# A change to a kernel

A Trainium2 kernel in Tile. Each change is traced through the code before it is run; then its result is given, and at the end why.

## The inputs

From the reference program:

~~~python
D_MODEL = 1024
BATCH = 1
SEQ = 256
DEPTH = 2
CHUNK = 64
N_MIXERS = 2
N_CONV_LAYERS = (DEPTH + 1) // 2
N_RET_LAYERS = DEPTH // 2
CONV_WIDTH = 31
RET_HEADS = 4
RET_QK_DIM = D_MODEL
RET_V_DIM = 2 * D_MODEL
RET_HEAD_QK = RET_QK_DIM // RET_HEADS
RET_HEAD_V = RET_V_DIM // RET_HEADS
ROPE_BASE = 10000.0
N_GROUPS = 4
EXPERTS_PER_GROUP = 8
N_EXPERTS = N_GROUPS * EXPERTS_PER_GROUP
TOP_K_IN_GROUP = 2
EXPERT_FF = D_MODEL // 2
DEEPNORM_ALPHA = (2.0 * DEPTH) ** 0.25
DEEPNORM_BETA = (8.0 * DEPTH) ** -0.25
LN_EPS = 1e-5
kernel_name = "hybrid_conv_retention_hmoe_deepnorm"
_drawn_inputs = setup_inputs
def setup_inputs(seed: int = 0) -> dict:
    key = jax.random.key(seed)
    ks = jax.random.split(key, 26)
    D, F = D_MODEL, EXPERT_FF
    nrm = jax.random.normal
    f32 = jnp.float32
    x = nrm(ks[0], (BATCH, SEQ, D), f32)
    offset = jax.random.randint(ks[1], (BATCH, 1), 0, 4096, dtype=jnp.int32)
    positions = (offset + jnp.arange(SEQ, dtype=jnp.int32)[None, :]).astype(jnp.int32)
    Lc, Lr = N_CONV_LAYERS, N_RET_LAYERS
    return {
        "x": x,
        "positions": positions,
        "conv_w_pw1": nrm(ks[2], (Lc, D, 2 * D), f32) * D ** -0.5,
        "conv_b_pw1": nrm(ks[3], (Lc, 2 * D), f32) * 0.02,
        "conv_w_dw": nrm(ks[4], (Lc, CONV_WIDTH, D), f32) * CONV_WIDTH ** -0.5,
        "conv_b_dw": nrm(ks[5], (Lc, D), f32) * 0.02,
        "conv_ln_g": 1.0 + 0.05 * nrm(ks[6], (Lc, D), f32),
        "conv_ln_b": nrm(ks[7], (Lc, D), f32) * 0.02,
        "conv_w_pw2": nrm(ks[8], (Lc, D, D), f32) * D ** -0.5 * DEEPNORM_BETA,
        "conv_b_pw2": nrm(ks[9], (Lc, D), f32) * 0.02,
        "ret_w_qkvg": nrm(ks[10], (Lr, D, 2 * RET_QK_DIM + 2 * RET_V_DIM), f32) * D ** -0.5,
        "ret_gn_g": 1.0 + 0.05 * nrm(ks[11], (Lr, RET_V_DIM), f32),
        "ret_gn_b": nrm(ks[12], (Lr, RET_V_DIM), f32) * 0.02,
        "ret_w_o": nrm(ks[13], (Lr, RET_V_DIM, D), f32) * RET_V_DIM ** -0.5 * DEEPNORM_BETA,
        "ln1_g": 1.0 + 0.05 * nrm(ks[14], (DEPTH, D), f32),
        "ln1_b": nrm(ks[15], (DEPTH, D), f32) * 0.02,
        "ln2_g": 1.0 + 0.05 * nrm(ks[16], (DEPTH, D), f32),
        "ln2_b": nrm(ks[17], (DEPTH, D), f32) * 0.02,
        "moe_w_grp": nrm(ks[18], (DEPTH, D, N_GROUPS), f32) * D ** -0.5,
        "moe_b_grp": nrm(ks[19], (DEPTH, N_GROUPS), f32) * 0.01,
        "moe_w_route": nrm(ks[20], (DEPTH, D, N_EXPERTS), f32) * D ** -0.5,
        "moe_b_route": nrm(ks[21], (DEPTH, N_EXPERTS), f32) * 0.01,
        "moe_w_gate": nrm(ks[22], (DEPTH, N_EXPERTS, D, F), f32) * D ** -0.5,
        "moe_w_up": nrm(ks[23], (DEPTH, N_EXPERTS, D, F), f32) * D ** -0.5,
        "moe_w_down": nrm(ks[24], (DEPTH, N_EXPERTS, F, D), f32) * F ** -0.5 * DEEPNORM_BETA,
    }
def setup_inputs(seed=0):
    import zlib
    import numpy as np
    out = dict(_drawn_inputs(seed))
    spreads = {}
    factors = {'conv_b_pw1': 5.773,
     'conv_b_dw': 4.317,
     'conv_ln_g': 3.234,
     'conv_ln_b': 6.319,
     'conv_b_pw2': 3.246,
     'ret_gn_g': 4.44,
     'ret_gn_b': 8.0,
     'moe_b_grp': 8.0,
     'moe_b_route': 6.7}
    for name, (base, spread) in spreads.items():
        noise = np.random.default_rng([zlib.crc32(name.encode()), seed]).standard_normal(out[name].shape)
        drawn = base * np.exp(spread * noise) if base else spread * noise
        out[name] = __import__('jax').numpy.asarray(drawn.astype(out[name].dtype))
    for name, factor in factors.items():
        out[name] = (out[name] * factor).astype(out[name].dtype)
    return out
~~~

## The kernel

This version passes the check below. Parts that the changes do not touch are left out, as marked.

~~~python
import math
from collections import deque
from contextlib import ExitStack
import concourse.bass as bass
import concourse.tile as tile
from concourse import mybir
from concourse.masks import make_identity
from concourse._compat import with_exitstack
F32 = mybir.dt.float32
F32R = mybir.dt.float32r
BF = mybir.dt.bfloat16
I32 = mybir.dt.int32
AF = mybir.ActivationFunctionType
OP = mybir.AluOpType
AX = mybir.AxisListType
P = 128
D = 1024
T = 256
KT = 8
DEPTH = 2
NE = 32
FF = 512
CAP = 64
CW = 31
NH = 4
VD = 2048
ALPHA = (2.0 * DEPTH) ** 0.25
EPS = 1e-5
RING = 12
# ... lines 30 to 36 stand in the diff
YB = 2
TAPS_PE = [2, 2, 2, 2, 2, 2, 2, 14]
TAPS_POOL = [11, 12, 11, 8, 12, 11, 12, 7]
NCC = 262
GT = 5
DG = 2
RW = 2 * DEPTH * KT
GATED_AT = 12
DKN = 384
RET_ORDER = [4, 0, 1, 2, 3, 5, 6, 7, 8, 9, 10, 11]
class Weights:
    def __init__(self, nc, ringp, splitp, pieces):
        self.nc, self.ringp, self.splitp, self.pieces = nc, ringp, splitp, pieces
        self.loaded = 0
        self.tiles, self.parts = {}, {}
        self.order = [2 * i + j for i, (_, sp) in enumerate(pieces) if sp for j in range(2)]
        self.nsplit = 0
        self.nused = 0
        self.at = 0
        self.between = []
        self.stop = len(pieces)
    def load(self, n=1):
        for _ in range(n):
            if self.loaded == len(self.pieces):
                return
            src = self.pieces[self.loaded][0]
            t = self.ringp.tile([P, 2048], F32, tag="ring", name=f"w{self.loaded}")
            if isinstance(src, list):
                v = t.rearrange("p (g a b) -> p g a b", g=2, b=P)
                for g in range(2):
                    self.nc.sync.dma_start(v[:, g], src[g])
                    if self.between:
                        self.between.pop(0)()
            else:
                v = t.rearrange("p (a b) -> p a b", a=src.shape[1])
                self.nc.sync.dma_start(v, src)
            self.tiles[self.loaded] = v
            self.loaded += 1
    def ahead(self, n, pool=False):
        while self.nsplit - self.nused < n and self.nsplit < len(self.order):
            u = self.order[self.nsplit]
            i, j = divmod(u, 2)
            if i >= min(self.loaded, self.stop):
                return
            w = self.tiles[i][:, 2 * j:2 * j + 2]
            hi = self.splitp.tile([P, 2, 512], F32R, tag="hi", name=f"h{u}")
            lo = self.splitp.tile([P, 2, 512], F32R, tag="lo", name=f"l{u}")
            self.nc.scalar.activation(hi, w, AF.Copy)
            (self.nc.gpsimd if pool else self.nc.vector).tensor_tensor(lo, w, hi.bitcast(F32), op=OP.subtract)
            self.parts[u] = (hi, lo)
            self.nsplit += 1
            if j:
                self.tiles.pop(i)
                self.load()
    def half(self):
        u = self.order[self.nused]
        self.nused += 1
        self.at = u // 2 + 1
        return self.parts.pop(u)
    def take(self):
        i = self.at
        self.at += 1
        return self.tiles.pop(i)
# ... lines 100 to 103 left out
def trunk(ctx, tc, a, out):
    nc = tc.nc
    ET = mybir.EngineType
    V, S, G, PE = nc.vector, nc.scalar, nc.gpsimd, nc.tensor
    ctx.enter_context(tc.manual_schedule(engines={ET.PE, ET.Activation, ET.DVE, ET.Pool}))
    consts = ctx.enter_context(tc.tile_pool(name="consts", bufs=1))
    ringp = ctx.enter_context(tc.tile_pool(name="ring", bufs=RING))
    splitp = ctx.enter_context(tc.tile_pool(name="split", bufs=SPLIT))
    small = ctx.enter_context(tc.tile_pool(name="small", bufs=2))
    handp = ctx.enter_context(tc.tile_pool(name="hand", bufs=4))
    psum = ctx.enter_context(tc.tile_pool(name="psum", bufs=2, space=bass.MemoryType.PSUM))
    def acc1(name):
        return psum.tile([P, 512], F32, tag="acc", name=name, bufs=4)
    def hand(name, dt):
        return handp.tile([P, 4, T], dt, tag="hd", name=name)
    def sm1(name, dt=F32):
        return psum.tile([P, 512], dt, tag="sm", name=name, bufs=4)
    pieces = []
    pw1 = a["conv_w_pw1"][0].rearrange("(k p) f -> p k f", p=P)
    for c in range(KT):
        pieces.append(([pw1[:, :, g * D + c * P:g * D + c * P + P] for g in (1, 0)], False))
    pieces += col_pieces(a["conv_w_pw2"][0], [0, 1, 0, 1], [0, 0, 1, 1], True)
    plan = {}
    def planned(e, q, *steps):
        plan.setdefault((e, q), []).extend(steps)
# ... lines 129 to 160 stand in the diff
        wd = a["moe_w_down"][L].rearrange("e (p k) f -> e p k f", k=4)
# ... lines 162 to 169 stand in the diff
        return o
    pieces += moe_pieces(0)
    ends = [len(pieces)]
    pieces += col_pieces(a["ret_w_qkvg"][0], [c for c in RET_ORDER for _ in range(2)], [0, 1] * 12, True)
    pieces += col_pieces(a["ret_w_o"][0], [0, 1] * 4, [0, 0, 1, 1, 2, 2, 3, 3], True)
    pieces += moe_pieces(1)
    ends.append(len(pieces))
    W = Weights(nc, ringp, splitp, pieces)
    cur = consts.tile([P, 2, D], F32, name="cur")
    cstk = ExitStack()
    cp = cstk.enter_context(tc.tile_pool(name="conv", bufs=1))
    pt = cp.tile([P, KT, 36], F32, name="pt")
    S.dma_start(pt, a["conv_par"])
    xT = cp.tile([P, KT, T], F32, tag="xTt", name="xT")
    def load_x(q):
        nc.sync.dma_start(xT[:, 4 * q:4 * q + 4], a["xT"][:, 4 * q:4 * q + 4])
    load_x(0)
    W.between.append(lambda: load_x(1))
    W.load(3)
    for tt in range(2):
# ... lines 190 to 199 left out
    iota1 = cc[:, 1:257]
    slot = cc[:, 257:258]
    invf = cc[:, 258:259]
    part = cc[:, 259:260]
    W.load(RING - 3)
    onesb = consts.tile([P, P], BF, name="onesb")
    V.memset(onesb, 1.0)
    def warm(n, after=None):
        if not n:
            return
        ps = sm1("warm").rearrange("p (a b) -> p a b", a=4)
        if after is not None:
            PE.matmul(ps[:, 0, 0:1], onesf, after[:, 0:1], start=True, stop=True)
        for _ in range(n):
            PE.matmul(ps, onesb, onesb[:, None, :].to_broadcast([P, 4, P]), start=True, stop=True)
    warm(WARM[0])
    ident = consts.tile([P, P], F32, name="ident")
    make_identity(nc, ident)
    identb = consts.tile([P, P], BF, name="identb")
    G.tensor_copy(identb, ident)
# ... lines 220 to 230 left out
    def row_bcast(src, n):
        return bass.AP(tensor=src.tensor, offset=src.offset, ap=[[0, P], [1, n]])
    def spread_rows(L, o):
        for n in range(4):
            ps = sm1(f"row{L}{n}")
            for k in range(4):
                q = L * 2 * KT + n * 4 + k
                PE.matmul(ps[:, k * P:(k + 1) * P], ident[:RW, q:q + 1].to_broadcast([RW, P]), lnr, start=True, stop=True)
            S.activation(o[:, n * 512:(n + 1) * 512], ps, AF.Copy)
    def layer_stats(tt, halves, name):
# ... lines 241 to 246 left out
        S.activation(std, mv[:, 1:2], AF.Sqrt, bias=epsc)
        return mv, std
    def layer_norm(tt, halves, g, b, st):
        mv, std = st
        r = small.tile([P, 1], F32, tag="rst", name=f"r{tt}")
        for n in range(2):
            hs = slice(n * 512, (n + 1) * 512)
            V.scalar_tensor_tensor(cur[:, tt, hs], halves[n], mv[:, 0:1], g[n], op0=OP.subtract, op1=OP.mult)
            if n == 0:
                V.reciprocal(r, std)
        for n in range(2):
            hs = slice(n * 512, (n + 1) * 512)
            V.scalar_tensor_tensor(cur[:, tt, hs], cur[:, tt, hs], r, b[n], op0=OP.mult, op1=OP.add)
    def preload(f):
        t = small.tile([P, 1], F32, tag="pre", name="pre")
        S.activation(t, epsc, f)
    def transposes(tt, evac):
        v = cur[:, tt].rearrange("t (k p) -> t k p", p=P)
        for q in range(2):
            ps = sm1(f"tr{tt}{q}").rearrange("p (a b) -> p a b", a=4)
            for k in range(4):
                PE.transpose(ps[:, k], v[:, q * 4 + k], ident)
            evac(ps, tt, q)
    def rotary_tables():
        ra, rb = hand("rota", F32), hand("rotb", F32)
        pi = ra[:, 0:2].rearrange("p a t -> p (a t)").bitcast(I32).rearrange("p (t two) -> p t two", two=2)
        src = a["positions"][0]
        nc.gpsimd.dma_start(pi, bass.AP(tensor=src.tensor, offset=src.offset, ap=[[0, P], [1, T]]).bitcast(I32).rearrange("p (t two) -> p t two", two=2))
        ang = ra[:, 2]
        G.tensor_copy(ang, pi[:, :, 0])
        G.tensor_scalar(ang, ang, invf, None, op0=OP.mult)
# ... lines 278 to 289 left out
        def rnd(o, i, m):
            G.tensor_scalar(o, i, m, None, op0=OP.add)
            G.tensor_scalar(o, o, m, None, op0=OP.subtract)
        def sub(part, c):
            G.tensor_scalar(tmp, part, c, None, op0=OP.mult)
            G.tensor_tensor(ang, ang, tmp, op=OP.subtract)
        G.tensor_scalar(k, ang, 1.0 / two_pi, None, op0=OP.mult)
# ... lines 297 to 306 left out
        G.tensor_scalar(k, ang, 1.0 / two_pi, None, op0=OP.mult)
# ... lines 308 to 312 left out
        def finish():
            S.activation(sinT, ang, AF.Sin)
            S.activation(tmp, ang, AF.Abs)
            S.activation(cosT, tmp, AF.Sin, bias=hpi, scale=-1.0)
        return finish
    mark = {}
    def conv(front):
# ... lines 320 to 328 left out
        stat = sm1("stat")
# ... lines 330 to 334 left out
        def diags(c):
            n = TAPS_PE[c]
            dgs[c] = cp.tile([P, n, P], F32, tag=f"dg{n}", bufs=DG if n < 6 else 1, name=f"dg{c}")
            for k in range(n):
                if c < 4 or c == KT - 1:
                    V.tensor_scalar(dgs[c][:, k], ident, pt[:, c, k:k + 1], None, op0=OP.mult)
                else:
                    S.activation(dgs[c][:, k], ident, AF.Copy, scale=pt[:, c, k:k + 1])
        def pointwise(c):
            w = W.take()
            ps = sm1(f"pw1_{c}").rearrange("p (a b) -> p a b", a=2)
# ... lines 346 to 350 left out
            W.load()
            pws[c] = ps
        def sigmoid(c):
            sg = cp.tile([P, T], F32, tag="sg", name=f"sg{c}", bufs=2)
            S.activation(sg, pws[c][:, 1], AF.Sigmoid, bias=pt[:, c, 35:36])
            return sg
        def gated(c, sg):
            ps = pws.pop(c)
            V.scalar_tensor_tensor(h[:, c, CW - 1:], ps[:, 0], pt[:, c, 34:35], sg, op0=OP.add, op1=OP.mult)
        def pe_taps(c):
            sums[c] = (acc1(f"dwa{c}"), acc1(f"dwb{c}"))
# ... lines 362 to 365 left out
        def side_taps(c, lo, hi):
            for k in list(taps(c)[1])[lo:hi]:
                src, wk = tap(c, k)
                if c not in gps:
                    gps[c] = cp.tile([P, T], F32, tag="gp", name=f"gp{c}", bufs=2)
                    S.activation(gps[c], src, AF.Identity, bias=pt[:, c, 31:32], scale=wk)
                else:
                    t = cp.tile([P, T], F32, tag="gt", name=f"gt{c}_{k}", bufs=GT)
                    S.activation(t, src, AF.Copy, scale=wk)
                    G.tensor_tensor(gps[c], gps[c], t, op=OP.add)
        def main_taps(c, lo, hi):
            for i, k in list(enumerate(taps(c)[2]))[lo:hi]:
                src, wk = tap(c, k)
                o = sums[c][1 if i < 2 else 1 - i % 2][:, :T]
                if i:
                    V.scalar_tensor_tensor(o, src, wk, o, op0=OP.mult, op1=OP.add)
                elif c > 1:
                    V.scalar_tensor_tensor(o, src, wk, shift, op0=OP.mult, op1=OP.add)
                else:
                    V.tensor_scalar(o, src, wk, None, op0=OP.mult)
        def merge(c, part):
            V.tensor_tensor(cv[:, c], sums[c][1 - part][:, :T], cv[:, c] if part else gps[c], op=OP.add)
        def square(c):
            sqs[c] = cp.tile([P, T], F32, tag="sq", name=f"sq{c}", bufs=2)
            S.activation(sqs[c], cv[:, c], AF.Square)
        def stats(c):
            for tt in range(2):
                for i, src in enumerate((cv[:, c], sqs[c])):
                    at = tt * 2 + i
                    PE.matmul(stat[:, at:at + 1], src[:, tt * P:(tt + 1) * P], onesf[:, 0:1],
                              start=c == 0 and at == 0, stop=c == KT - 1, skip_group_check=True)
        def residual(tt):
            for n in range(2):
                PE.matmul(accs[tt][n], ident, cur[:, tt, n * 512:(n + 1) * 512], start=True, stop=False)
# ... lines 400 to 403 left out
        for c in range(KT):
# ... lines 405 to 412 left out
            if c == 1:
                ps = sm1("shiftp")
# ... lines 415 to 439 left out
        W.ahead(4, pool=True)
# ... lines 441 to 488 left out
    def norms(accs, lg, lb, name, front, ahead=2):
# ... lines 490 to 492 left out
        W.ahead(ahead, pool=True)
# ... lines 494 to 504 left out
    def project(sh, sl, nk, accs, before=None, fresh=None):
        def mm(w, kq, j, n, tts, ks):
            hi, lo = w
# ... lines 508 to 516 left out
        both = range(2)
# ... lines 518 to 576 left out
    def retention(front):
# ... lines 578 to 582 left out
        with tc.tile_pool(name="ret", bufs=1) as rp:
            for tt in range(2):
                G.tensor_scalar(cur[:, tt], cur[:, tt], ALPHA, None, op0=OP.mult)
            def t4(name, dt=F32):
                return rp.tile([P, 2, 512], dt, tag="t4", bufs=T4, name=name)
# ... lines 588 to 592 left out
            def load_gn(h):
                gns[h] = rp.tile([P, 2, 512], F32, tag="gn", name=f"gn{h}")
                hs = slice(h * 512, (h + 1) * 512)
                nc.sync.dma_start(gns[h][:, 0], row_bcast(a["ret_gn_g"][0, hs], 512))
                nc.sync.dma_start(gns[h][:, 1], row_bcast(a["ret_gn_b"][0, hs], 512))
            def qk_chunk(c):
                ps = [acc1(f"qk{c}{i}").rearrange("p (b t) -> p b t", b=2) for i in range(2)]
                for j in range(4):
                    hi, lo = W.half()
                    for k in range(2):
                        kt = j * 2 + k
                        for ct in range(4):
                            cs = slice(ct * P, (ct + 1) * P)
                            o = ps[ct // 2][:, ct % 2]
                            PE.matmul(o, hi[:, k, cs], xh(kt), start=kt == 0 and ct % 2 == 0, stop=False,
                                      skip_group_check=True)
                            PE.matmul(o, hi[:, k, cs], xl(kt), start=False, stop=False, skip_group_check=True)
                            PE.matmul(o, lo[:, k, cs], xh(kt), start=False, stop=kt == KT - 1, skip_group_check=True)
                    W.ahead(4)
                for i in range(2):
                    v, o = ps[i], qk[(c % 2) * 2 + i][:, c // 2 * 2:c // 2 * 2 + 2]
                    t1 = rp.tile([P, 2, T], F32, tag="on", bufs=2, name=f"ro{c}{i}")
                    V.tensor_tensor(o, v, cosT[:, None, :].to_broadcast([P, 2, T]), op=OP.mult)
                    V.tensor_tensor(t1, v, sinT[:, None, :].to_broadcast([P, 2, T]), op=OP.mult)
                    G.tensor_tensor(o[:, 0], o[:, 0], t1[:, 1], op=OP.subtract)
                    G.tensor_tensor(o[:, 1], o[:, 1], t1[:, 0], op=OP.add)
            def vg_half(ps, half):
                for j in range(2):
                    hi, lo = W.half()
                    for k in range(2):
                        kt = half * 4 + j * 2 + k
                        for tt in range(2):
                            ts = slice(tt * P, (tt + 1) * P)
                            PE.matmul(ps[tt], xh(kt)[:, ts], hi[:, k], start=kt == 0, stop=False)
                            PE.matmul(ps[tt], xh(kt)[:, ts], lo[:, k], start=False, stop=False)
                            PE.matmul(ps[tt], xl(kt)[:, ts], hi[:, k], start=False, stop=kt == KT - 1)
                    W.ahead(4)
            def scores(h):
                p = rp.tile([P, DKN], F32, tag="pT", name=f"pT{h}")
                ps = sm1(f"sc{h}")
# ... lines 633 to 637 left out
                V.tensor_tensor(p, ps[:, :DKN], dms[h], op=OP.mult)
# ... lines 639 to 641 left out
            def attend(h, p):
                gg[h] = t4(f"gg{h}")
                for it in range(2):
                    po = sm1(f"o{h}{it}")
# ... lines 646 to 653 left out
                    S.activation(std, mv[:, 1:2], AF.Sqrt, bias=epsc)
                    o = gg[h][:, it]
                    V.scalar_tensor_tensor(o, po, mv[:, 0:1], gns[h][:, 0], op0=OP.subtract, op1=OP.mult)
                    r = small.tile([P, 1], F32, tag="rst", name=f"or{h}{it}")
                    V.reciprocal(r, std)
                    V.scalar_tensor_tensor(o, o, r, gns[h][:, 1], op0=OP.mult, op1=OP.add)
                if h + 1 < NH:
                    load_gn(h + 1)
            def gate(h, ps):
                for tt in range(2):
                    sg = rp.tile([P, 512], F32, tag="on", bufs=2, name=f"sg{h}{tt}")
                    S.activation(sg, ps[tt], AF.Silu)
                    V.tensor_tensor(gg[h][:, tt], gg[h][:, tt], sg, op=OP.mult)
            def y_tiles(h):
                yh[h], yl[h] = [t4(f"y{p}{h}", F32R).rearrange("p a (b t) -> p (a b) t", t=T) for p in "hl"]
                for tt in range(2):
                    ps = sm1(f"yt{h}{tt}").rearrange("p (a b) -> p a b", a=4)
                    for k in range(4):
                        PE.transpose(ps[:, k], gg[h][:, tt, k * P:(k + 1) * P], ident)
                    ts = slice(tt * P, (tt + 1) * P)
                    S.activation(yh[h][:, :, ts], ps, AF.Copy)
# ... lines 675 to 678 left out
            for tt in range(2):
                S.activation(vv[0][:, tt], mark["v0"][tt], AF.Copy)
# ... lines 681 to 683 left out
            for c in range(5, 12):
                ps = [acc1(f"vg{c}{tt}") for tt in range(2)]
                vg_half(ps, 0)
                if 0 <= c - 6 < NH:
                    attend(c - 6, p.pop(c - 6))
# ... lines 689 to 693 left out
                if c < 8:
                    vv[c - 4] = t4(f"vv{c - 4}")
                    for tt in range(2):
                        S.activation(vv[c - 4][:, tt], ps[tt], AF.Copy)
# ... lines 698 to 702 left out
            accs = [[acc1(f"wo_{tt}{n}") for n in range(2)] for tt in range(2)]
            for n in range(2):
                PE.matmul(accs[1][n], ident, cur[:, 1, n * 512:(n + 1) * 512], start=True, stop=False)
# ... lines 706 to 710 left out
            for n in range(2):
                V.tensor_tensor(rows[n], accs[0][n], rows[n], op=OP.add)
            norms([rows, accs[1]], cut(lg), cut(lb), "lnr", front)
    def moe_front(L):
        xT = []
        def evac(ps, tt, q):
# ... lines 717 to 719 left out
            else:
                S.activation(o, ps, AF.Copy)
        def front(tt):
            if tt == 0:
                xT.extend(hand(f"xr{L}{q}", F32) for q in range(2))
                mark["lg"] = sm1("lg")[:, 0:72].rearrange("p (a b) -> p a b", a=2)
            lgp = mark["lg"]
            PE.matmul(lgp[:, tt], onesf[0:1, :], brt[0:1, L], start=True, stop=False, skip_group_check=True)
            transposes(tt, evac)
            ts = slice(tt * P, (tt + 1) * P)
            for kt in range(KT):
                PE.matmul(lgp[:, tt], xT[kt // 4][:, kt % 4, ts], wrt[:, L, kt], start=False, stop=kt == KT - 1,
                          skip_group_check=True)
        return front
    def moe(L, next_front):
        lgp = mark["lg"]
        with tc.tile_pool(name=f"moe{L}", bufs=1) as mp:
            x1h = mp.tile([P, 2, KT, P], F32R, tag="x1h", name="x1h")
            x1l = mp.tile([P, 2, KT, P], F32R, name="x1l")
            comb = mp.tile([P, 2, NE], F32, name="comb")
            posm = mp.tile([P, 2, NE], F32, name="posm")
            posT = mp.tile([NE, T], BF, name="posT")
            flag = mp.tile([1, 1], I32, name="flag")
            with tc.tile_pool(name=f"exp{L}", bufs=1) as ep:
                for tt in range(2):
                    v = cur[:, tt].rearrange("t (p k) -> t p k", k=KT)
                    hv = x1h[:, tt].rearrange("t k p -> t p k")
                    lv = x1l[:, tt].rearrange("t k p -> t p k")
                    S.activation(hv, v, AF.Copy)
                    G.tensor_tensor(lv, v, hv.bitcast(F32), op=OP.subtract)
                route(L, ep, lgp, comb, posm, posT, flag)
                fin = experts(L, mp, ep, x1h, x1l, comb, posm, posT, flag)
                norms([fin[0], fin[1]], *mark["ln2"], f"lnm{L}", next_front(), 4)
    def route(L, ep, lg, comb, posm, posT, flag):
        space = ep.tile([P, 1024], F32, tag="gl", name=f"route{L}")
# ... lines 755 to 761 left out
        def t2b():
            return words(NE).bitcast(BF).rearrange("p (a b) -> p a b", a=2)
        def bc(x, n):
            return x[:, :, None].to_broadcast([P, 2, n])
        def first_max(x, n, is_first=OP.is_equal):
# ... lines 767 to 770 left out
            V.tensor_tensor(eq, x, bc(m, n), op=OP.is_equal)
            V.scalar_tensor_tensor(eq, eq, -64.0, iota[:, None, :n].to_broadcast([P, 2, n]), op0=OP.mult, op1=OP.add)
# ... lines 773 to 779 left out
        V.scalar_tensor_tensor(me.rearrange("p t (g e) -> p t g e", g=4),
                               goh[:, :, :, None].to_broadcast([P, 2, 4, 8]), -1.0e30,
                               lg[:, :, 4:36].rearrange("p t (g e) -> p t g e", g=4), op0=OP.mult, op1=OP.add)
        gs = t2(4)
        V.tensor_tensor(gs, lg[:, :, 0:4], bc(gm, 4), op=OP.subtract)
        S.activation(gs, gs, AF.Exp)
        m1, oh1 = first_max(me, 32)
        V.scalar_tensor_tensor(me, oh1, -2.0e30, me, op0=OP.mult, op1=OP.add)
        m2, oh2 = first_max(me, 32)
        mb = t2b()
        V.tensor_tensor(mb, oh1, oh2, op=OP.add)
        mask = t2(32)
        V.tensor_tensor(mask, oh1, oh2, op=OP.add)
        pp = sm1("pos")[:, 0:64].rearrange("p (a b) -> p a b", a=2)
# ... lines 794 to 796 left out
        V.tensor_tensor(m2, m2, m1, op=OP.subtract)
        ex = t2(1)
        S.activation(ex, m2, AF.Exp)
        V.scalar_tensor_tensor(posm, pp, 1.0, mask, op0=OP.add, op1=OP.mult)
        def rest():
            pg = t2(1)
            V.tensor_reduce(pg, gs, op=OP.add, axis=AX.X)
            g1 = t2(1)
            V.scalar_tensor_tensor(g1, ex, 1.0, pg, op0=OP.add, op1=OP.mult)
            V.reciprocal(g1, g1)
            V.tensor_tensor(ex, ex, g1, op=OP.mult)
            V.tensor_tensor(oh1, oh1, bc(g1, 32), op=OP.mult)
            V.tensor_tensor(oh2, oh2, bc(ex, 32), op=OP.mult)
            V.tensor_tensor(comb, oh1, oh2, op=OP.add)
            posb = t2b()
            V.tensor_copy(posb, posm)
            over = t2b()
            V.tensor_scalar(over, posm, CAP + 1.0, None, op0=OP.is_ge)
            def turned():
                pt = sm1("posT", BF)
                for tt in range(2):
                    PE.transpose(pt[:NE, tt * P:(tt + 1) * P], posb[:, tt], identb)
                fp = sm1("flag")
                PE.matmul(fp[:1, 0:64], onesb[:, 0:1], over.rearrange("p a b -> p (a b)"), start=True, stop=True)
                V.tensor_copy(posT, pt[:NE, :T])
                ff = words(1)[:1]
                V.tensor_reduce(ff, fp[:1, 0:64], op=OP.add, axis=AX.X)
                V.tensor_copy(flag, ff)
# ... lines 825 to 886 stand in the diff
                gsl[pr] = ep.tile([P, 1], F32, tag="gsl", name=f"gsl{pr}", bufs=2)
                for j in range(2):
                    js = slice(j * CAP, (j + 1) * CAP)
                    V.tensor_copy(gsl[pr][js], gp[js, j:j + 1])
        def down(es, kt):
            pr = es[0] // 2
            if pr not in ys:
                ys[pr] = [acc1(f"y{pr}{n}") for n in range(2)]
            if kt % 2 == 0:
                for e in es:
                    wds[e] = W.take()
            for n in range(2):
                for e in es:
                    j = e % 2
                    PE.matmul(ys[pr][n][j * CAP:(j + 1) * CAP], hs[e][:, kt], wds[e][:, kt % 2, n * 512:(n + 1) * 512],
                              start=kt == 0, stop=kt == 3)
            if kt % 2:
                W.load(len(es))
        def places(pr):
            sp = sm1(f"sp{pr}")
            for j in range(2):
                e = 2 * pr + j
                PE.matmul(sp[j * CAP:(j + 1) * CAP, :T], identb[:NE, e:e + 1].to_broadcast([NE, CAP]), posT,
                          start=True, stop=True)
            s0[pr] = ep.tile([P, T], F32R, tag="s0", name=f"s0{pr}", bufs=2)
            V.tensor_scalar(s0[pr], sp[:, :T], slot, None, op0=OP.is_equal)
        def parts(pr):
            g = gsl[pr]
            yh, yl = [hand(f"y{p}{pr}", F32R).rearrange("p a t -> p (a t)").rearrange("p (n c) -> p n c", n=2) for p in "hl"]
            for n in range(2):
                S.activation(yh[:, n], ys[pr][n], AF.Copy, scale=g)
                V.scalar_tensor_tensor(yl[:, n], ys[pr][n], g, yh[:, n].bitcast(F32), op0=OP.mult, op1=OP.subtract)
            ys[pr] = (yh, yl)
        def scatter(pr, on=None):
            for tt in range(2):
                for n in range(2):
                    held = on and tt in on
                    ps = on[tt][n] if held else sm1(f"sc{pr}{tt}{n}")
                    for i in range(2):
                        PE.matmul(ps, s0[pr][:, tt * P:(tt + 1) * P], ys[pr][i][:, n], start=not held and i == 0,
                                  stop=i == 1 and (pr == NE // 2 - 1 or not held))
                    if not held:
                        o = halves(tt)[n]
                        V.tensor_tensor(o, ps, o, op=OP.add)
        def begin(tt):
            fin[tt] = [sm1(f"fin{tt}{n}") for n in range(2)]
            for n in range(2):
                PE.matmul(fin[tt][n], ident, halves(tt)[n], start=True, stop=False)
        def run(e, q):
            for what, *step in plan.get((e, q), ()):
                if what == "down":
                    down(*step)
                elif what == "turn":
                    turn(*step)
                elif what == "begin":
                    begin(*step)
                elif what == "parts":
                    places(*step)
                    parts(*step)
                else:
                    scatter(*step, fin)
        fin = {}
        W.stop = ends[L]
        one_hots(0)
# ... lines 951 to 992 stand in the diff
        W.stop = len(pieces)
        W.ahead(AH, pool=True)
        scatter(p, fin)
# ... lines 996 to 1013 stand in the diff
                ps = sm1(f"og{r}").rearrange("p (k c) -> p k c", k=KT)
                for kt in range(KT):
                    for i in range(4):
                        nc.tensor.matmul(ps[:, kt], x32[i // 2][:, i % 2, kt], o[:, i % 2], start=i == 0, stop=i == 3)
                nc.vector.tensor_copy(xg, ps)
# ... lines 1019 to 1025 stand in the diff
                    nc.tensor.transpose(pt[:CAP, tt * P:(tt + 1) * P], o[:, tt], ident)
                s = row[:CAP]
                nc.vector.tensor_copy(s, pt[:CAP, :T])
# ... lines 1029 to 1035 stand in the diff
                nc.scalar.activation(sg, gu[0][:CAP], AF.Silu)
                h = mid[0][:, 512:1024].rearrange("s (k p) -> s k p", k=4)
                nc.vector.scalar_tensor_tensor(h.rearrange("s k p -> s p k"), sg.rearrange("s (p k) -> s p k", k=4), g,
                                               gu[1][:CAP].rearrange("s (p k) -> s p k", k=4),
                                               op0=OP.mult, op1=OP.mult)
# ... lines 1041 to 1052 stand in the diff
                for n in range(2):
                    nc.vector.tensor_copy(ysb[:, n], y[n][:CAP])
                for tt in range(2):
                    for n in range(2):
                        ps = sm1(f"os{r}{tt}{n}")
                        nc.tensor.matmul(ps, s[:, tt * P:(tt + 1) * P], ysb[:, n], start=True, stop=True)
                        c = cur[:, tt, n * 512:(n + 1) * 512]
                        nc.vector.tensor_tensor(c, ps, c, op=OP.add)
    def out_front():
        def front(tt):
            for n in range(2):
                nc.sync.dma_start(out[0, tt * P:(tt + 1) * P, n * 512:(n + 1) * 512], halves(tt)[n])
        return front
    conv(moe_front(0))
    moe(0, ret_front)
    retention(moe_front(1))
    moe(1, out_front)
def _constants():
    import numpy as np
    cc = np.zeros((P, NCC), np.float32)
    cc[:, 0:257] = np.arange(257)[None, :]
    cc[:, 257] = np.arange(P) % CAP + 1
# ... lines 1075 to 1117 left out
~~~

## The check

Each version is built for the chip and then run in the instruction-level simulator with its race detector on. The run must end, and the outputs must be finite and agree with the reference within bounds. A version can fail by a data race, a semaphore race, a deadlock, NaN or inf, wrong values, a read of memory that it has not written, or a refusal by the build. The simulator fills memory that was never written with NaN and refuses most reads of bytes that still belong to an earlier tile. Tile gives a tile its slot at its first write; tiles of one tag take their slots in the order in which the code first writes them, while other ready work may be reordered; a deadlock over slots is found when the kernel is built.

## Change 1, to the kernel above

~~~diff
--- before.py
+++ after.py
@@ -30,7 +30,6 @@
 OVER_AT = 22
 T4 = 9
 SPLIT = 4
-PAIRED = 14
 AH = 2
 ROWS_AT = (29, 0)
 WARM = [11, 8, 8, 0, 2, 0, 2, 3]
@@ -129,32 +128,16 @@
     for p in range(NE // 2):
         e, both = 2 * p + 2, (2 * p, 2 * p + 1)
         planned(e - 1, 0, ("turn", e - 2))
-        if p < PAIRED:
-            planned(e, 1, ("turn", e - 1))
+        if p < NE // 2 - 1:
+            planned(e, 0, ("turn", e - 1))
             planned(e, 2, ("down", both, 0))
             planned(e, 3, ("down", both, 1))
-            if p < PAIRED - 1:
-                planned(e + 1, 0, ("down", both, 2))
-                planned(e + 1, 1, ("down", both, 3), ("parts", p))
-                planned(e + 2, 0, ("scatter", p))
-            else:
-                planned(e, 3, ("down", both, 2), ("down", both, 3))
-                planned(e + 1, 0, ("parts", p))
-                planned(e + 1, 2, ("scatter", p))
+            planned(e + 1, 0, ("down", both, 2))
+            planned(e + 1, 1, ("down", both, 3), ("parts", p))
+            planned(e + 2, 0, ("scatter", p))
         else:
-            if both[1] < NE - 1:
-                planned(e, 0, ("turn", e - 1))
-            for x in both:
-                if x < NE - 2:
-                    planned(x + 1, 1, ("down", (x,), 0))
-                    planned(x + 1, 2, ("down", (x,), 1))
-                    planned(x + 1, 3, ("down", (x,), 2))
-                    planned(*((x + 2, 0) if x % 2 == 0 else (x + 1, 3)), ("down", (x,), 3))
+            planned(e, 0, ("turn", e - 1), *[("down", both, k) for k in range(4)])
     planned(NE - 2, 3, ("begin", 0))
-    planned(NE - 1, 0, ("parts", NE // 2 - 2))
-    planned(NE - 1, 2, *[("down", (NE - 2,), k) for k in (0, 1)])
-    planned(NE - 1, 3, ("scatter", NE // 2 - 2), *[("down", (NE - 2,), k) for k in (2, 3)])
-    planned(NE, 0, *[("down", (NE - 1,), k) for k in range(4)])
     def moe_pieces(L):
         wg = a["moe_w_gate"][L].rearrange("e (p k) f -> e p k f", k=KT)
         wu = a["moe_w_up"][L].rearrange("e (p k) f -> e p k f", k=KT)
@@ -162,8 +145,8 @@
         o = []
         for e in range(NE + 1):
             for q in range(4):
-                if e < NE:
-                    o.append(((wg, wu)[q % 2][e, :, q // 2 * 4:q // 2 * 4 + 4, :], True))
+                if e < NE and q % 2 == 0:
+                    o += [(w[e, :, 2 * q:2 * q + 4, :], False) for w in (wg, wu)]
                 for step in plan.get((e, q), ()):
                     if step[0] == "down" and step[2] % 2 == 0:
                         o += [(wd[x, :, step[2]:step[2] + 2, :], False) for x in step[1]]
@@ -825,62 +808,55 @@
             return turned
         mark["rest"] = rest
     def experts(L, mp, ep, x1h, x1l, comb, posm, posT, flag):
-        xg, gsl, gls, hs, s0, ys, ohs, gus, wds = {}, {}, {}, {}, {}, {}, {}, {}, {}
-        def one_hots(pr):
-            o = ep.tile([P, 2, 2, CAP], F32R, tag="oh", name=f"oh{pr}", bufs=2)
-            V.tensor_tensor(o, iota1[:, None, None, :CAP].to_broadcast([P, 2, 2, CAP]),
-                            posm[:, :, 2 * pr:2 * pr + 2, None].to_broadcast([P, 2, 2, CAP]), op=OP.is_equal)
-            ohs[pr] = o
-        def gather(pr, qs=range(4)):
-            o = ohs[pr]
+        xg, gsl, gws, hs, s0, ys, ohs, gus, wds = {}, {}, {}, {}, {}, {}, {}, {}, {}
+        def one_hots(qd):
+            o = ep.tile([P, 2, 4, CAP], F32R, tag="oh", name=f"oh{qd}", bufs=2)
+            V.tensor_tensor(o, iota1[:, None, None, :CAP].to_broadcast([P, 2, 4, CAP]),
+                            posm[:, :, 4 * qd:4 * qd + 4, None].to_broadcast([P, 2, 4, CAP]), op=OP.is_equal)
+            ohs[qd] = o
+        def gather(qd, qs):
+            o = ohs[qd]
             if 0 in qs:
-                xg[pr] = ep.tile([P, KT, 2, 2 * CAP], F32R, tag="xg", name=f"xg{pr}", bufs=2)
-            x = xg[pr]
+                xg[qd] = [splitp.tile([P, 4, 4 * CAP], F32, tag=t, name=f"xg{t}{qd}") for t in ("hi", "lo")]
             for q in qs:
-                ps = sm1(f"gp{pr}{q}").rearrange("p (k e h c) -> p k e h c", k=2, e=2, h=2)
+                ps = sm1(f"gp{qd}{q}").rearrange("p (k s) -> p k s", k=2)
                 for k in range(2):
-                    for h, src in enumerate((x1h, x1l)):
-                        for tt in range(2):
-                            PE.matmul(ps[:, k, :, h], src[:, tt, q * 2 + k], o[:, tt], start=tt == 0, stop=tt == 1)
-                S.activation(x[:, q * 2:q * 2 + 2], ps.rearrange("p k e h c -> p k e (h c)"), AF.Copy)
+                    for i in range(4):
+                        src, tt = (x1h, x1l)[i // 2], i % 2
+                        PE.matmul(ps[:, k], src[:, tt, q * 2 + k], o[:, tt].rearrange("p e c -> p (e c)"),
+                                  start=i == 0, stop=i == 3)
+                S.activation(xg[qd][q // 2][:, q % 2 * 2:q % 2 * 2 + 2], ps, AF.Copy)
         def gate_up(e, i):
-            j, m = divmod(i, 2)
             if i == 0:
-                gus[e] = [acc1(f"gu{e}{m}") for m in range(2)]
-            for b in range(2):
-                hi, lo = W.half()
-                for k in range(2):
-                    kt = j * 4 + b * 2 + k
-                    l = xg[e // 2][:, kt, e % 2]
-                    PE.matmul(gus[e][m], l, hi[:, k], start=kt == 0, stop=False)
-                    PE.matmul(gus[e][m], l, lo[:, k], start=False, stop=kt == KT - 1)
-                if i < 3 or b == 0:
-                    W.ahead(4)
-        def hidden(e, m):
-            if m == 0:
-                gls[e] = ep.tile([CAP, 2, 512], F32, tag="gl", name=f"gl{e}")
-            gl = gls[e]
-            S.activation(gl[:, m], gus[e][m][CAP:P], AF.Copy)
-            V.tensor_tensor(gl[:, m], gus[e][m][0:CAP], gl[:, m], op=OP.add)
-            if m == 0:
-                return
-            gus.pop(e)
-            S.activation(gl[:, 0], gl[:, 0], AF.Silu)
-            hs[e] = ep.tile([CAP, 4, P], F32, tag="h", name=f"h{e}")
-            V.tensor_tensor(hs[e].rearrange("s k p -> s p k"), gl[:, 0].rearrange("s (p k) -> s p k", k=4),
-                            gl[:, 1].rearrange("s (p k) -> s p k", k=4), op=OP.mult)
-            W.ahead(4)
+                gus[e] = acc1(f"gu{e}")
+            if i % 2 == 0:
+                gws[e] = W.take(), W.take()
+            for k in range(2):
+                kt = i * 2 + k
+                l = xg[e // 4][kt // 4][:, kt % 4, e % 4 * CAP:(e % 4 + 1) * CAP]
+                for m, w in enumerate(gws[e]):
+                    PE.matmul(gus[e][m * CAP:(m + 1) * CAP], l, w[:, i % 2 * 2 + k], start=kt == 0, stop=kt == KT - 1)
+            if i % 2:
+                gws.pop(e)
+                W.load(2)
+        def hidden(e):
+            gu = gus.pop(e)
+            gl = ep.tile([P, 1024], F32, tag="gl", name=f"gl{e}")[CAP:, 0:512]
+            S.activation(gl, gu[:CAP], AF.Silu)
+            hs[e] = ep.tile([P, 4, P], F32, tag="h", name=f"h{e}")[CAP:]
+            V.tensor_tensor(hs[e].rearrange("s k p -> s p k"), gl.rearrange("s (p k) -> s p k", k=4),
+                            gu[CAP:].rearrange("s (p k) -> s p k", k=4), op=OP.mult)
         def turn(e):
             h = hs[e]
             ps = sm1(f"hT{e}")
             p = ps[:, 0:256].rearrange("p (k c) -> p k c", k=4)
             for k in range(4):
-                PE.transpose(p[:, k], h[:, k], ident[:CAP, :CAP])
+                PE.transpose(p[:, k], h[:, k], ident[CAP:, CAP:])
             if e % 2 == 0:
                 pr, gp = e // 2, ps[:, 256:258]
                 for tt in range(2):
-                    PE.matmul(gp, ohs[pr][:, tt].rearrange("p j c -> p (j c)").bitcast(F32), comb[:, tt, e:e + 2],
-                              start=tt == 0, stop=tt == 1)
+                    PE.matmul(gp, ohs[e // 4][:, tt, e % 4:e % 4 + 2].rearrange("p j c -> p (j c)").bitcast(F32),
+                              comb[:, tt, e:e + 2], start=tt == 0, stop=tt == 1)
             hs[e] = ep.tile([P, 4, CAP], F32, tag="h32", name=f"h32{e}", bufs=3)
             S.activation(hs[e], p, AF.Copy)
             if e % 2 == 0:
@@ -951,42 +927,38 @@
         warm(WARM[5])
         gather(0, range(2))
         turned = mark["rest"]()
-        one_hots(1)
         for e in range(NE):
-            p = e // 2
             if e == OVER_AT:
                 rv = nc.values_load(flag[0:1, 0:1], min_val=0, max_val=T * NE)
-                big = ep.tile([P, 2048], F32, tag="xg", name="ovx", bufs=2)
+                wts, big = [splitp.tile([P, 1024], F32, tag=t, name=f"ov{t}{L}") for t in ("hi", "lo")]
                 mid = [ep.tile([P, 1024], F32, tag="gl", name="ovgl")[:CAP], hand("ovy", F32).rearrange("p a t -> p (a t)")[:CAP]]
                 row = ep.tile([P, T], F32, tag="s0", name="ovs", bufs=2)
                 pair = [acc1(f"ov{n}") for n in range(2)]
                 with tc.If(rv > 0):
-                    overflow(L, x1h, x1l, comb, posm, big, mid, row, pair)
-            for q in range(4):
-                gate_up(e, q)
-                if e == 0 and q == 0:
+                    overflow(L, x1h, x1l, comb, posm, wts, big, mid, row, pair)
+            for i in range(4):
+                gate_up(e, i)
+                if e == 0 and i == 0:
+                    gather(0, range(2, 4))
                     turned()
                     for tt in range(2):
                         G.tensor_scalar(cur[:, tt], cur[:, tt], ALPHA, None, op0=OP.mult)
-                if q == 0 and e % 2 == 0 and 0 < e < NE - 2:
-                    one_hots(p + 1)
-                if e == 0 and q == 1:
-                    gather(0, range(2, 4))
-                if q > 1:
-                    hidden(e, q - 2)
-                run(e, q)
-                if (e, q) == ROWS_AT:
+                if i == 3:
+                    hidden(e)
+                run(e, i)
+                if e + 4 < NE and e % 4 == 1 and i == 0:
+                    one_hots(e // 4 + 1)
+                if e + 2 < NE and e % 4 == 2:
+                    gather(e // 4 + 1, [i])
+                if (e, i) == ROWS_AT:
                     rows = mp.tile([P, 2048], F32, tag="x1h", name=f"rows{L}")
                     spread_rows(L, rows)
-            if e % 2 == 0 and e + 2 < NE:
-                gather(p + 1)
             if L == 0 and e == 0:
                 mark["rot"] = rotary_tables()
             if L == 0 and e == 4:
                 mark["rot"]()
         p = NE // 2 - 1
         places(p)
-        turn(NE - 1)
         run(NE, 0)
         begin(1)
         parts(p)
@@ -996,18 +968,18 @@
         rows = cut(rows)
         mark["ln2"] = rows[0:2], rows[2:4]
         return fin
-    def overflow(L, x1h, x1l, comb, posm, big, mid, row, pair):
+    def overflow(L, x1h, x1l, comb, posm, wts, big, mid, row, pair):
         wg = a["moe_w_gate"][L].rearrange("e (p k) f -> e p k f", k=KT)
         wu = a["moe_w_up"][L].rearrange("e (p k) f -> e p k f", k=KT)
         wd = a["moe_w_down"][L].rearrange("e (p k) f -> e p k f", k=4)
         x32 = [x1h.bitcast(F32), x1l.bitcast(F32)]
         with tc.For_i(0, NE) as e:
             es = bass.ds(e, 1)
-            pe, ce = big[:, 1920:1922], big[:, 1922:1924]
+            pe, ce = big[:, 896:898], big[:, 898:900]
             nc.vector.tensor_copy(pe, posm[:, :, es].rearrange("p a b -> p (a b)"))
             nc.vector.tensor_copy(ce, comb[:, :, es].rearrange("p a b -> p (a b)"))
             for r in range(1, T // CAP):
-                o = big[:, 1536:1664].rearrange("p (a c) -> p a c", a=2)
+                o = big[:, 512:640].rearrange("p (a c) -> p a c", a=2)
                 nc.vector.tensor_tensor(o, iota1[:, None, r * CAP:(r + 1) * CAP].to_broadcast([P, 2, CAP]),
                                         pe[:, :, None].to_broadcast([P, 2, CAP]), op=OP.is_equal)
                 xg = big[:, 0:512].rearrange("p (k c) -> p k c", k=KT)
@@ -1019,7 +991,7 @@
                 gp = sm1(f"ogs{r}")
                 for tt in range(2):
                     nc.tensor.matmul(gp[:CAP, 0:1], o[:, tt], ce[:, tt:tt + 1], start=tt == 0, stop=tt == 1)
-                g = big[:CAP, 1924:1925]
+                g = big[:CAP, 900:901]
                 nc.vector.tensor_copy(g, gp[:CAP, 0:1])
                 pt = sm1(f"ot{r}")
                 for tt in range(2):
@@ -1029,7 +1001,7 @@
                 gu = pair
                 for m, wsrc in enumerate((wg, wu)):
                     for kt in range(KT):
-                        w = big[:, 512 + kt % 2 * 512:1024 + kt % 2 * 512]
+                        w = wts[:, kt % 2 * 512:kt % 2 * 512 + 512]
                         nc.sync.dma_start(w, wsrc[es, :, kt, :].rearrange("o p f -> (o p) f"))
                         nc.tensor.matmul(gu[m][:CAP], xg[:, kt], w, start=kt == 0, stop=kt == KT - 1)
                 sg = mid[0][:, 0:512]
@@ -1041,12 +1013,12 @@
                 pt = sm1(f"oh{r}")[:, 0:256].rearrange("p (k c) -> p k c", k=4)
                 for k in range(4):
                     nc.tensor.transpose(pt[:, k], h[:, k], ident[:CAP, :CAP])
-                ht = big[:, 1664:1920].rearrange("p (k c) -> p k c", k=4)
+                ht = big[:, 640:896].rearrange("p (k c) -> p k c", k=4)
                 nc.vector.tensor_copy(ht, pt)
                 y = pair
                 for n in range(2):
                     for kt in range(4):
-                        w = big[:, 512 + kt % 2 * 512:1024 + kt % 2 * 512]
+                        w = wts[:, kt % 2 * 512:kt % 2 * 512 + 512]
                         nc.sync.dma_start(w, wd[es, :, kt, n * 512:(n + 1) * 512].rearrange("o p f -> (o p) f"))
                         nc.tensor.matmul(y[n][:CAP], ht[:, kt], w, start=kt == 0, stop=kt == 3)
                 ysb = mid[1].rearrange("s (n c) -> s n c", n=2)
~~~

### Trace

1. Hunks in order.
 - `PAIRED` goes.
 - The plan is rewritten: odd turns move to `(e, 0)`, all downs are paired, and pair 15 runs at `(32, 0)`.
 - `moe_pieces` marks gate and up pieces unsplit, two at q = 0 and two at q = 2.
 - `one_hots` and `gather` work on four experts. `xg` moves to the `splitp` tags `hi`/`lo`, and `oh` doubles to 2 KiB per buffer.
 - `gate_up` uses one `acc` bank, with gate on partitions 0-63 and up on 64-127.
 - `hidden` and `turn` work on partitions 64-127.
 - The loop reorders `one_hots`, `gather` and `turn`.
 - `overflow` gets `wts` and a smaller `big`, both in `splitp`.

2. Does weight order match use order? `o += [(w[e, :, 2 * q:2 * q + 4, :], False) for w in (wg, wu)]` gives k 0:4 at q = 0 and 4:8 at q = 2, gate first. `gws[e] = W.take(), W.take()` runs at i = 0 and 2, before `run(e, i)`, and the pieces put downs after the gate/up pair of the same q.
 - e = 2: w0, w0', then at q = 2 w4, w4', then down k = 0 of experts 0 and 1. The code takes the same.
 - e = 3: gate/up, then down k = 2.
 - `(32, 0)`: k = 0 of 30 and 31, then k = 2 of both; `down` takes two at kt 0 and two at kt 2. The orders agree.

3. Does `self.at` start right? It is set by the last `half()`: the final pw2 half gives piece 12, the first MoE piece. Layer 1 starts after the last `ret_w_o` half likewise. Loads equal takes: `W.load(2)` per gate/up pair and `W.load(len(es))` per down pair, each after the matmuls that read the tiles. Twelve ring slots hold at most four taken tiles, so a new load always has an earlier reader that will free it.

4. Could a stray `W.ahead` split something too early? The MoE has 128 + 64 = 192 pieces, so retention starts at 204. At the conv norms `loaded` is 12 + 8 + 4 = 24, and `if i >= min(self.loaded, self.stop): return` stops it. At the end of layer 0 `loaded` is 216, so piece 204 is present for `W.ahead(AH, pool=True)`.

5. Slots of `hi` and `lo`, four each. pw2 and `ret_w_o` halves are all consumed before the experts begin. `xg[qd]` lives from `gather` at e = 4qd − 2 to `gate_up(4qd + 3, 3)`; at most two live together. At e = 22, `xg[5]`, the overflow pair and then `xg[6]` make at most three. Each tile is 4 × 256 × 4 = 4096 bytes, as is `[P, 2, 512]`. Removing the old `xg` (2 × 8 KiB) outweighs the 2 KiB growth of `oh`, so space falls.

6. Is every `xg` byte written before a read? q = 0, 1 fill the `hi` tile at kt 0-3 and q = 2, 3 the `lo` tile at kt 4-7. `gather(0, range(2))` precedes the loop; `gather(0, range(2, 4))` runs at `(0, 0)`, while kt 4 is first read at i = 2. A middle one: `one_hots(4)` at e = 13, `gather(4, [i])` at e = 14, first use at e = 16. Last: `one_hots(7)` at e = 25, `gather(7)` at e = 26, use at e = 28. The guards `e + 4 < NE` and `e + 2 < NE` exclude 29 and 30.

7. `x1h` is replaced by `rows` at `(29, 0)`. The last gather ended at `(26, 3)`, and overflow reads at 22, so nothing reads it afterwards.

8. `oh` has two buffers. `ohs[qd]` is last read by `turn(4qd + 2)` at `(4qd + 3, 0)`; `one_hots(qd + 2)` comes at e = 4qd + 5. That is later.

9. PSUM groups. In `gather`, k is the outer loop, so group k = 0 closes before k = 1 clears the bank's bits; the Trainium skill's PSUM page says only bits go, not data. In `gate_up` two groups are open in one bank, on partitions 0-63 and 64-127. Does the second start destroy the first? The same page says the zero region covers only the quadrants written, so quadrants 0-1 and 2-3 are independent. Two 64-row outputs start at legal column tiles 0 and 64.

10. `hidden`: `S.activation(gl, gu[:CAP], AF.Silu)` reads partitions 0-63 and writes 64-127, lane shift by 64; the replaced code moved 64-127 to 0-63 on the same engine. The multiply takes SBUF `gl` and PSUM `gu[CAP:]`, one PSUM input, all starting at 64. The partial tiles are read only on the written half. `gl` also held the route's workspace, whose last use is in `turned()` at `(0, 0)`; `hidden(0)` follows at `(0, 3)`.

11. `turn`: data on rows 64-127 against `ident[CAP:, CAP:]`, which is a 64 × 64 identity at the same start partition; output is 128 × 64. The gate-weight matmul in that bank spans all 128 rows, so it shares rows with the transposes and is no disjoint row tile. `ohs[e // 4][:, tt, e % 4:e % 4 + 2]` at even e gives 0:2 or 2:4, contiguous 128 columns, matching `comb[:, tt, e:e + 2]`.

12. Other tags.
 - `h`: written at `(e, 3)`, read at `(e + 1, 0)`; one buffer holds.
 - `h32`: hs[2p], hs[2p+1] and hs[2p+2] overlap until `(2p + 3, 1)`; hs[2p+3] comes at `(2p + 4, 0)`. Three suffice.
 - `gsl`: pair p is read at `(2p + 3, 1)`, pair p + 2 written at `(2p + 5, 0)`.
 - `acc`: at most one `gu` plus two `y`, and `pair` at e = 22 finds the banks free.

13. The `hd` tag at e = 22: `ovy` comes before `scatter(9)` while that pair's two tiles live. Would the rotary tiles make five? Their remaining uses are partly in left-out lines; the plan for pairs up to 12 has parts at `(e + 1, 1)` and scatter at `(e + 2, 0)` on both sides of the diff, so occupancy there does not change.

14. The tail. `(32, 0)` runs `scatter(14)`, `turn(31)`, then the downs, because p = 14 planned first. `fin[0]` takes two `sm` banks from `(30, 3)`, leaving two for turns, places and the tt = 1 scatters. `scatter(14)` adds its tt = 1 half to `cur` before `begin(1)` reads it. `places(15)` gets an `s0` slot: s0[13] was freed at `(30, 0)`.

15. Overflow layout in `big`: 0:512, 512:640, 640:896, 896:898, 898:900, 900:901, disjoint and within 1024. Weights use both halves of `wts`, ordered by Tile.

16. Numerics: `x1h` and `x1l` are now summed in PSUM and stored as F32, and weights multiply as F32, so no precision term is dropped. The riskiest new access is the pair of groups in one `gus` bank, closed by the quadrant rule and `gus[e][m * CAP:(m + 1) * CAP]`. No fault was found; the forecast is a pass, with left-out lines as the remaining uncertainty.

Verdict before the run: it passes the check (chance of passing: 84 in 100).

### Result

The version passed the check. It also gave the right result on a Trainium2 chip.

## Why change 1 passed

A near version deadlocked:

~~~text
DeadlockException: Deadlock detected!
Tile ovx0_2956 (needed by I-2962, BassTileConditionalBlock from kernel.py::937) is waiting for a slot of tag 'ring' of pool 'ring' (bufs=12); all of that tag's slots are held by w140_2842, w141_2844, w142_2860, w143_2862, w144_2872, w145_2874, w146_2903, w147_2905, w148_2911, w149_2913, w150_2934, w151_2936.
If the tiles on a line above must be live at the same time, raise bufs= for their tag or give some of them another tag.
  line 1086, in kernel: with tile.TileContext(nc) as tc:
~~~

From that version to this one (the hunks that bear on the fault; 6 others are left out):

~~~diff
--- before.py
+++ after.py
@@ -931,10 +931,10 @@
             if e == OVER_AT:
                 rv = nc.values_load(flag[0:1, 0:1], min_val=0, max_val=T * NE)
-                big = ringp.tile([P, 2048], F32, tag="ring", name=f"ovx{L}")
+                wts, big = [splitp.tile([P, 1024], F32, tag=t, name=f"ov{t}{L}") for t in ("hi", "lo")]
                 mid = [ep.tile([P, 1024], F32, tag="gl", name="ovgl")[:CAP], hand("ovy", F32).rearrange("p a t -> p (a t)")[:CAP]]
                 row = ep.tile([P, T], F32, tag="s0", name="ovs", bufs=2)
                 pair = [acc1(f"ov{n}") for n in range(2)]
                 with tc.If(rv > 0):
-                    overflow(L, x1h, x1l, comb, posm, big, mid, row, pair)
+                    overflow(L, x1h, x1l, comb, posm, wts, big, mid, row, pair)
             for i in range(4):
                 gate_up(e, i)
~~~

The place most easily broken is the storage for the overflow block, reserved at `e == OVER_AT` (22) before that expert's `gate_up`.

Recount of the ring there: 12 pieces precede the MoE, experts 0 to 21 take 88 gate/up pieces, and e = 2 to 21 take 40 down pieces. So piece 140 is the next to be taken. `W.load` refills after every take, so all 12 `ring` slots hold loaded, untaken pieces.

The near version asked for `ringp.tile([P, 2048], F32, tag="ring", ...)` there. Its message lists exactly w140 to w151 as holders. Their first readers, `gate_up(22, 0)` onwards, stand behind the `If` block that needs `ovx0`, so no slot could come free.

This version writes `wts, big = [splitp.tile([P, 1024], F32, tag=t, ...) for t in ("hi", "lo")]`. With `SPLIT = 4`, each tag then holds `xg[5]` and the overflow tile, and later `xg[6]`: at most three of four. All earlier holders have their readers before the block.

The deciding rule, that a slot which the block needs must be freed by readers ahead of the block where `tc.manual_schedule` keeps their engine's order, comes from the message together with the code's order.

The trace in hindsight. Step 5 decided it: its count of `xg[5]`, the overflow pair and `xg[6]` is at most three against four slots, and recounting confirms it. Step 3 adds that the ring keeps being refilled, which explains why the ring could not have served. Step 16 ranks the `gus` bank as riskiest; the near run instead shows the overflow storage as the tight spot. Step 13 rested on left-out rotary lines; the pass settles its doubt about a fifth `hd` tile under the build. Step 10's account of the route workspace also leans partly on left-out lines. The chip result supports the partition-64 operands and the two groups in one bank. Whether `rv > 0` was ever met is not shown: the overflow body counts as not run.

To carry over. When scratch for a conditional block is taken from a prefetch ring, count the tiles loaded but not yet read at that point in program order. If they fill the tag and `tc.manual_schedule` (or another fixed order) keeps their readers after the block, the build deadlocks.
